# A change to a kernel

A Trainium2 kernel in Tile for eight cores. Each change is traced through the code before it is run; then its result is given, and at the end why.

## The inputs

From the reference program:

~~~python
D_MODEL = 2048
BATCH = 1
SEQ = 256
DEPTH = 1
CHUNK = 64
D_HGRN = D_MODEL // 2
HGRN_HEAD_DIM = 128
HGRN_HEADS = D_HGRN // HGRN_HEAD_DIM
D_POOL = D_MODEL - D_HGRN
POOL_WINDOWS = (2, 4, 8, 16)
N_POOL_GROUPS = len(POOL_WINDOWS)
POOL_GROUP_DIM = D_POOL // N_POOL_GROUPS
D_IN = 4 * D_HGRN + D_POOL
D_FF = 5632
RMS_EPS = 1e-6
kernel_name = "hymba_style_hgrn2_pool_macaron_block"
_drawn_inputs = setup_float32
def setup_float32(seed: int = 0) -> dict:
    key = jax.random.key(0)
    ks = jax.random.split(key, 20)
    n = jax.random.normal
    def gain(k, d):
        return 1.0 + 0.02 * n(k, (DEPTH, d), jnp.float32)
    return {
        "x": n(ks[0], (BATCH, SEQ, D_MODEL), jnp.float32),
        "ffn1_pre_g": gain(ks[1], D_MODEL),
        "ffn1_w_gate": n(ks[2], (DEPTH, D_MODEL, D_FF), jnp.float32) * D_MODEL ** -0.5,
        "ffn1_w_up": n(ks[3], (DEPTH, D_MODEL, D_FF), jnp.float32) * D_MODEL ** -0.5,
        "ffn1_w_down": n(ks[4], (DEPTH, D_FF, D_MODEL), jnp.float32) * D_FF ** -0.5,
        "ffn1_post_g": gain(ks[5], D_MODEL),
        "mix_pre_g": gain(ks[6], D_MODEL),
        "w_in": n(ks[7], (DEPTH, D_MODEL, D_IN), jnp.float32) * D_MODEL ** -0.5,
        "hgrn_lb_logits": n(ks[8], (DEPTH + 1, D_HGRN), jnp.float32),
        "hgrn_g_norm": gain(ks[9], HGRN_HEAD_DIM),
        "w_pool": n(ks[10], (DEPTH, N_POOL_GROUPS, POOL_GROUP_DIM, POOL_GROUP_DIM), jnp.float32) * POOL_GROUP_DIM ** -0.5,
        "pool_scale": gain(ks[11], D_POOL),
        "w_out": n(ks[12], (DEPTH, D_MODEL, D_MODEL), jnp.float32) * D_MODEL ** -0.5,
        "mix_post_g": gain(ks[13], D_MODEL),
        "ffn2_pre_g": gain(ks[14], D_MODEL),
        "ffn2_w_gate": n(ks[15], (DEPTH, D_MODEL, D_FF), jnp.float32) * D_MODEL ** -0.5,
        "ffn2_w_up": n(ks[16], (DEPTH, D_MODEL, D_FF), jnp.float32) * D_MODEL ** -0.5,
        "ffn2_w_down": n(ks[17], (DEPTH, D_FF, D_MODEL), jnp.float32) * D_FF ** -0.5,
        "ffn2_post_g": gain(ks[18], D_MODEL),
    }
def setup_float32(seed=0):
    import zlib
    import numpy as np
    out = dict(_drawn_inputs(seed))
    spreads = {}
    factors = {'ffn1_pre_g': 3.28,
     'ffn1_post_g': 4.731,
     'hgrn_g_norm': 24.148,
     'pool_scale': 18.369,
     'mix_post_g': 10.977,
     'ffn2_pre_g': 18.521,
     'ffn2_post_g': 35.168}
    for name, (base, spread) in spreads.items():
        noise = np.random.default_rng([zlib.crc32(name.encode()), seed]).standard_normal(out[name].shape)
        drawn = base * np.exp(spread * noise) if base else spread * noise
        out[name] = __import__('jax').numpy.asarray(drawn.astype(out[name].dtype))
    for name, factor in factors.items():
        out[name] = (out[name] * factor).astype(out[name].dtype)
    return out
def setup_inputs():
    return {k: jnp.asarray(v).astype(jnp.bfloat16) for k, v in setup_float32(0).items()}
~~~

## The kernel

This version passes the check below. Parts that the changes do not touch are left out, as marked.

~~~python
import numpy as np
import ml_dtypes
from contextlib import ExitStack
import concourse.tile as tile
import concourse.bass as bass
from concourse import mybir
BF = mybir.dt.bfloat16
F32 = mybir.dt.float32
ALU = mybir.AluOpType
ACT = mybir.ActivationFunctionType
ENG = mybir.EngineType
GROUPS = [list(range(8))]
EPS = 1e-6
POOL_W = (2, 4, 8, 16)
def input_shard_spec():
    ax = ("core_a", "core_b", "hbm")
    return {
        "ffn1_w_gate": (None, None, ax),
        "ffn1_w_up": (None, None, ax),
        "ffn1_w_down": (None, ax, None),
        "ffn2_w_gate": (None, None, ax),
        "ffn2_w_up": (None, None, ax),
# ... lines 23 to 36 left out
    for lv in range(7):
# ... lines 38 to 46 left out
        ss = np.arange(2 * n)[:, None]
# ... lines 48 to 53 left out
C_MASK, C_SEL = 256, 128
C_N = 256 + 1024
class Sched:
    def __init__(self):
        self.free = dict(T=0.0, V=0.0, A=0.0, G=0.0, N=0.0)
        self.now = 0.0
        self.q = []
        self.n = 0
        self.flags = {}
        self.parked = {}
    def spawn(self, gen, prio, at=0.0):
        self.n += 1
        th = [gen, prio, self.n, None, at]
        self.step(th, None)
    def step(self, th, val):
# ... lines 69 to 78 left out
        else:
            th[3], th[4] = req
            self.q.append(th)
    def set(self, key, t):
        self.flags[key] = t
        for th in self.parked.pop(key, ()):
            th[3], th[4] = "N", max(self.now, t)
            self.q.append(th)
    def run(self):
        while self.q:
            best = min(self.q, key=lambda th: (max(th[4], self.free[th[3]]), th[1], th[2]))
            self.q.remove(best)
            self.now = max(self.now, best[4], self.free[best[3]])
            self.cur = best[1]
            if best[3] == "T":
                gap = self.now - self.free["T"]
                if gap > 0.6:
                    self.filler(int(0.6 * gap / 0.27))
            self.step(best, self.now)
        assert not self.parked, list(self.parked)
def kernel(tc, ins, outs):
# ... lines 100 to 105 left out
    V, A, G, T, D = nc.vector, nc.scalar, nc.gpsimd, nc.tensor, nc.sync
    with ExitStack() as es:
        wp = es.enter_context(tc.tile_pool(name="w", bufs=1))
        sp = es.enter_context(tc.tile_pool(name="s", bufs=1))
        tp = es.enter_context(tc.tile_pool(name="t", bufs=2))
        px = tc.tile_pool(name="x", bufs=1)
        xp = px.__enter__()
        pp = es.enter_context(tc.tile_pool(name="ps", bufs=8, space=bass.MemoryType.PSUM))
        def bank(shape, dt=F32):
            return pp.tile(shape, dt, name="bank", tag="bank")
        gu = wp.tile([128, 16, 1408], BF, name="gu")
        wd = wp.tile([128, 6, 2048], BF, name="wd")
        win = wp.tile([128, 16, 768], BF, name="win")
        wo = wp.tile([128, 2, 2048], BF, name="wo")
        xb = [xp.tile([128, 2048], BF, name=f"xb{h}") for h in range(2)]
        cst = sp.tile([128, C_N], BF, name="cst")
        ident = cst[:, 0:128]
        gp16 = sp.tile([16, 128], BF, name="gp16")
        ones = sp.tile([128, 128], F32, name="ones")
        g5 = sp.tile([8, 4, 256], BF, name="g5")
        xsb = sp.tile([128, 2, 256], BF, name="xsb")
        lbl = sp.tile([2, 128], BF, name="lbl")
        gnb = sp.tile([128, 128], BF, name="gnb")
        gp2 = sp.tile([128, 256], BF, name="gp2")
        psc = sp.tile([1, 128], BF, name="psc")
        ptm = sp.tile([128, 3, 128], BF, name="ptm")
        wpl = sp.tile([128, 2, 128], BF, name="wpl")
        paced = []
        def load(o, i, depth=None):
            ins_ = D.dma_start(out=o, in_=i)
            if depth and len(paced) >= depth:
                tc.add_manual_dep(
                    ins_.ins,
                    paced[-depth].ins.name,
                    mybir.DependencyInfo(mybir.DependencyClass.Sync, mybir.DependencyReason.DATA),
                    reason="pace",
                )
            paced.append(ins_)
        def load_gu(n, k0, k1, depth=None):
            for k in range(k0, k1):
                for j, w in enumerate(("gate", "up")):
                    src = ins[f"ffn{n}_w_{w}"][0].rearrange("(k p) f -> p k f", p=128)
                    load(gu[:, k, j * 704 : (j + 1) * 704], src[:, k], depth)
        wd2 = win[:].rearrange("p k f -> p (k f)").rearrange("p (r f) -> p r f", r=8)
        def load_wd2(depth=None):
            src = ins["ffn2_w_down"][0].rearrange("(r q) f -> r q f", r=8)
            for c in range(3):
                p = 96 if c == 2 else 128
                sc = src[:, 256 * c : 256 * c + 2 * p].rearrange("r (p k) f -> p r (k f)", k=2)
                for r in range(0, 8, 2):
                    load(wd2[0:p, r : r + 2, c * 512 : (c + 1) * 512], sc[:, r : r + 2], depth)
        wv = ins["w_in"][0].rearrange("(k p) c -> p k c", p=128)
        def load_win(depth, i):
            o, n, c0 = ((0, 128, pid * 128 + 1024), (128, 128, pid * 128), (256, 128, pid * 128 + 2048), (384, 128, pid * 128 + 3072), (512, 256, grp * 256 + 4096))[i]
            for k in range(0, 16, 4):
                load(win[:, k : k + 4, o : o + n], wv[:, k : k + 4, bass.ds(c0, n)], depth)
        def load_wo(depth):
            for c in range(2):
                for j in range(2):
                    load(wo[:, j, c * 1024 : (c + 1) * 1024], ins["w_out"][0][bass.ds(pid * 128 + j * 1024, 128), c * 1024 : (c + 1) * 1024], depth)
        a2a = [sp.tile([128, 8, 256], BF, name=f"a2a{h}") for h in range(2)]
        ag = [sp.tile([128, 8, 256], BF, name=f"ag{h}") for h in range(2)]
        rtok = [sp.tile([128, 8, 1], F32, name=f"rtok{h}") for h in range(2)]
        sst = [sp.tile([128, 8, 1], F32, name=f"sst{h}") for h in range(2)]
        x2f = a2a
        hag = [[wd[:, h * 3 + c].rearrange("p (r f) -> p r f", r=8) for c in range(3)] for h in range(2)]
        cc = es.enter_context(
            tc.collective(replica_groups=GROUPS, shared_outs=[t[:] for t in a2a + ag + rtok + sst + [wd]], sems=20)
        )
        keys = [(kind, st, h) for st in range(2) for h in range(2) for kind in ("a", "g")]
        keys += [(kind, h) for kind in ("r", "x", "h0", "h1", "h2", "y") for h in range(2)]
        semof = dict(zip(keys, cc.sems))
        A.dma_start(out=gp16[:], in_=ins["ffn1_pre_g"][0].rearrange("(k p) -> k p", p=128))
        A.dma_start(out=cst[:, 0:256], in_=cst_d[:, 0:256])
        A.dma_start(out=lbl[:], in_=ins["hgrn_lb_logits"][:, :])
        A.dma_start(out=psc[:], in_=ins["pool_scale"][:, :])
        for c in range(2):
            load(xb[0][:, c * 1024 : (c + 1) * 1024], ins["x"][0, 0:128, c * 1024 : (c + 1) * 1024])
        load_gu(1, 0, 4)
        load(xb[1][:], ins["x"][0, 128:256])
        load_gu(1, 4, 9)
        pid = D.partition_id()
        grp = nc.s_assert_within(pid >> 1, 0, 3)
        load_gu(1, 9, 10)
        load(ones[:], ones_d[:, :])
        load_gu(1, 10, 11)
        for h in range(2):
            xv = ins["x"][0][bass.ds(pid * 16 + h * 128, 16), :].rearrange("t (b c) -> b t c", b=8)
            load(xsb[:, h], xv)
            load_gu(1, 11 + h, 12 + h)
        for i, nm in enumerate(("ffn1_post_g", "mix_pre_g", "mix_post_g", "ffn2_pre_g")):
            load(g5[:, i], ins[nm][0].rearrange("(b c) -> b c", b=8))
            if i % 2:
                load_gu(1, 13 + i // 2, 14 + i // 2)
        load_gu(1, 15, 16)
        wd1 = ins["ffn1_w_down"][0]
        for k in range(6):
            p = 128 if k < 5 else 64
            load(wd[0:p, k], wd1[k * 128 : k * 128 + p], 4)
            if k == 3:
                load(gnb[:], ins["hgrn_g_norm"][:].partition_broadcast(128))
        load_win(4, 0)
        load_win(4, 1)
        load_win(4, 2)
        load_win(4, 3)
        load(cst[:, 256:], cst_d[:, 256:])
        load_win(3, 4)
        load(gp2[:], ins["ffn2_post_g"][0][bass.ds(pid * 256, 256)].partition_broadcast(128))
        load(ptm[:].rearrange("p a b -> p (a b)"), pt_d[:, :, :].rearrange("g p c -> (g p) c")[bass.ds(pid * 128, 128), :])
        load(wpl[:], ins["w_pool"][0, 0].rearrange("(j p) d -> p j d", p=128))
        load_wo(2)
        eps4 = sp.tile([128, 1], F32, name="eps4")
        mhalf = sp.tile([128, 1], F32, name="mhalf")
        gall = sp.tile([128, 4, 256], BF, name="gall")
        gT = sp.tile([128, 16], F32, name="gT")
        xT1 = [xp.tile([128, 16, 128], BF, name=f"xT1_{h}") for h in range(2)]
        ff = [sp.tile([128, 64 >> lv, 4], F32, name=f"ff{lv}") for lv in range(7)]
        hh = [sp.tile([128, 768], BF, name=f"hh{h}") for h in range(2)]
        stt4 = [sp.tile([128, 2, 4], F32, name=f"stt4{h}") for h in range(2)]
        warm = sp.tile([128, 512], BF, name="warm")
# ... lines 226 to 228 left out
        mix = {}
        S = Sched()
        LAT = 0.2
        def op(eng, ready, dur, fn):
            now = yield (eng, ready)
            fn()
            S.free[eng] = now + dur
            return now + dur + LAT
        def mm(n):
            return n / 1950.0
        def v1(n):
            return 0.075 + n * 1.04e-3
        def v2(n):
            return 0.075 + n * 0.52e-3
        def ac(n):
            return 0.09 + n * 0.83e-3
        def gp(n):
            return 0.12 + n * 2.0e-3
        def either(ready, n, fv, fa):
            if max(S.free["A"], ready) <= max(S.free["V"], ready):
                t = yield from op("A", ready, ac(n), fa)
            else:
                t = yield from op("V", ready, v1(n), fv)
            return t
        def copy_any(ready, n, o, i):
            t = yield from either(ready, n, lambda: V.tensor_copy(o, i), lambda: A.copy(o, i))
            return t
        def rms_pow(ready, ms_ap, scale, eps, r, n=1):
            v = tp.tile([128, n], F32, name=f"rv{n}")
            t = yield from op(
                "V", ready, v1(n), lambda: V.tensor_scalar(out=v[:], in0=ms_ap, scalar1=scale, scalar2=eps, op0=ALU.mult, op1=ALU.add)
            )
            m = mhalf[:] if n == 1 else mhalf[:].to_broadcast([128, n])
            t = yield from op("G", t, 0.45 + 2e-3 * n, lambda: G.tensor_tensor(out=r, in0=v[:], in1=m, op=ALU.pow))
            return t
        def x_prep(h, ready):
            for q in range(4):
                yield from x_quad(h, q, ready[q // 2])
        def x_quad(h, q, ready):
            box = {}
            def f():
                box["ps"] = bank([128, 4, 128], BF)
                for j in range(4):
                    kt = q * 4 + j
                    T.transpose(box["ps"][:, j], xb[h][:, kt * 128 : (kt + 1) * 128], ident)
            t = yield from op("T", ready, 4 * mm(128), f)
            def fv():
                V.tensor_tensor(
                    out=xT1[h][:, q * 4 : q * 4 + 4],
                    in0=box["ps"][:],
                    in1=gT[:, q * 4 : q * 4 + 4].unsqueeze(2).to_broadcast([128, 4, 128]),
                    op=ALU.mult,
                )
            def fa():
                for j in range(4):
                    kt = q * 4 + j
                    A.activation(xT1[h][:, kt], box["ps"][:, j], ACT.Copy, scale=gT[:, kt : kt + 1])
            S.spawn(x_evac(h, q, t, fv, fa), h - 4)
        def x_evac(h, q, t, fv, fa):
            yield ("flag", "gT")
            t = max(t, S.now)
            if q % 2 == 0:
                t = yield from op("V", t, v1(512), fv)
            else:
                t = yield from op("A", t, 4 * ac(128), fa)
            S.set(("xT", h, q), t)
        def x_stats(h, ready):
            junk = tp.tile([128, 2048], BF, name="ysb")
            ss = sp.tile([128, 1], F32, name=f"ss0{h}")
            t = yield from op("A", ready, ac(2048), lambda: A.activation(junk[:], xb[h][:], ACT.Square, accum_out=ss[:]))
            r = sp.tile([128, 1], F32, name=f"r0{h}")
            t = yield from rms_pow(t, ss[:], 1.0 / 2048, EPS, r[:])
            S.set(("r", 0, h), t)
            mix["r", 0, h] = r[:]
        CW = (256, 256, 192)
        def ffn(st, h, lhs, k_major):
            banks = [None] * 3
            def gmm(k, c):
                if banks[c] is None:
                    banks[c] = bank([128, 512])
                w = CW[c]
                T.matmul(
                    banks[c][:, 0 : 2 * w].rearrange("p (a b) -> p a b", a=2),
                    lhsT=lhs(k),
                    rhs=gu[:, k].rearrange("p (a b) -> p a b", a=2)[:, :, c * 256 : c * 256 + w],
                    start=k == 0,
                    stop=k == 15,
                )
            hT = tp.tile([128, 6, 128], BF, name="hT")
            if st == 0:
                kk = 16 if k_major else 8
                order = [(k, c) for k in range(kk) for c in range(3)]
                order += [(k, c) for c in range(3) for k in range(kk, 16)]
            else:
                order = [(k, c) for c in range(3) for k in range(16)]
                if k_major:
                    order = [(k, c) for k in range(16) for c in range(3)]
            seen = set()
            for k, c in order:
                if st == 0 and c == 0 and k % 4 == 0:
                    yield ("flag", ("xT", h, k // 4))
                t = yield from op("T", arr["gu", st, k], mm(2 * CW[c]), lambda: gmm(k, c))
                if k == 15:
                    S.spawn(h_chunk(st, h, c, banks[c], hT, t), h - 4)
            S.set(("gu done", st, h), t)
            if st == 2:
                yield from down2(h)
                return
            y = tp.tile([128, 2048], BF, name="ysb")
            boxes = [{} for _ in range(4)]
            def dmm(c, k):
                if k == 0:
                    boxes[c]["b"] = bank([128, 512])
                T.matmul(boxes[c]["b"][:], lhsT=hT[:, k], rhs=wd[:, k, c * 512 : (c + 1) * 512], start=k == 0, stop=k == 5)
            order = [(c, k) for c in range(4) for k in range(6)]
            if (st, h) == (0, 0):
                order = [(c, k) for k in range(6) for c in range(4)]
            if h == 1:
                order = [(c, k) for k0, k1 in ((0, 4), (4, 6)) for c in (0, 1) for k in range(k0, k1)] + order[12:]
            for c, k in order:
                if c < 2 and k % 2 == 0:
                    yield ("flag", ("hT", st, h, k // 2))
                t = yield from op("T", arr["wd", st, k], mm(512), lambda: dmm(c, k))
                if k == 5:
                    S.spawn(evac(st, h, c, y, boxes[c]["b"], t), h - 4)
            yield from c_send(st, h, y)
        def down2(h):
            box = {}
            def dmm(c, r):
                if c == 0 and r == 0:
                    box["b"] = bank([128, 256])
                p = CW[c] // 2
                for j in range(2):
                    T.matmul(
                        box["b"][:],
                        lhsT=hag[h][c][0:p, r, j * 128 : (j + 1) * 128],
                        rhs=wd2[0:p, r, c * 512 + j * 256 : c * 512 + (j + 1) * 256],
                        start=c == 0 and r == 0 and j == 0,
                        stop=c == 2 and r == 7 and j == 1,
                    )
            for c in range(3):
                yield ("flag", ("hT", 2, h, c))
                for r in range(8):
                    t = yield from op("T", arr["wd", 2, c], 2 * mm(256), lambda: dmm(c, r))
            S.spawn(final(h, box["b"], t), h - 6)
        def final(h, b, t):
            ss = sp.tile([128, 1], F32, name=f"ssy{h}")
            yg = sp.tile([128, 256], BF, name=f"ygb{h}")
            junk = tp.tile([128, 256], BF, name="jk")
            tv = yield from op("V", t, v1(256), lambda: V.tensor_tensor(out=yg[:], in0=b[:], in1=gp2[:], op=ALU.mult))
            ta = yield from op("A", t, ac(256) + 0.1, lambda: A.activation(junk[:], b[:], ACT.Square, accum_out=ss[:]))
            incs = []
            def f1():
                incs.append(cc.remote_dma_broadcast_einops(ag[h][:], yg[:], remote_sem=semof["y", h], repeat="R p f -> S p R f"))
            def f2():
                incs.append(cc.remote_dma_broadcast_einops(sst[h][:], ss[:], remote_sem=semof["y", h], repeat="R p f -> S p R f"))
                cc.wait_inc(semof["y", h], sum(incs), acquire=[ag[h][:], sst[h][:]])
            yield from op("G", tv, 0.3, f1)
            t = yield from op("G", ta, 0.3, f2)
            t = t + 2.3
            s1 = sp.tile([128, 1], F32, name=f"s1{h}")
            rr = sp.tile([128, 1], F32, name=f"rr{h}")
            t = yield from op(
                "V", t, 0.1, lambda: V.tensor_reduce(out=s1[:], in_=sst[h][:, :, 0], axis=mybir.AxisListType.X, op=ALU.add)
            )
            if h == 1:
                rt = sp.tile([128, 1], F32, name="rt")
                t = yield from op("A", t, 0.1, lambda: A.activation(rt[:], s1[:], ACT.Sqrt, scale=4.0 / 2048, bias=eps4[:]))
                t = yield from op("V", t, 0.08, lambda: V.reciprocal(rr[:], rt[:]))
            else:
                t = yield from rms_pow(t, s1[:], 4.0 / 2048, 4.0 * EPS, rr[:])
            yf = ag[h][:].rearrange("p r c -> p (r c)")
            xf = x2f[h][:].rearrange("p r c -> p (r c)")
            xo = tp.tile([128, 2048], BF, name="ysb")
            ys = tp.tile([128, 2048], BF, name="ysb") if h else None
            rows = slice(h * 128, (h + 1) * 128)
            def stt(e, lo, hi):
                e.scalar_tensor_tensor(out=xo[:, lo:hi], in0=yf[:, lo:hi], scalar=rr[:], in1=xf[:, lo:hi], op0=ALU.mult, op1=ALU.add)
            def put(lo, hi):
                D.dma_start(out=out[0, rows, lo:hi], in_=xo[:, lo:hi])
            if h == 0:
                for lo in range(0, 2048, 512):
                    yield from op("V", t, v1(512), lambda: stt(V, lo, lo + 512))
                    yield from op("N", S.now, 0, lambda: None)
                put(0, 2048)
                return
            def piece(e, lo, hi):
                if e != "S":
                    ta = yield from op("A", t, ac(hi - lo), lambda: A.activation(ys[:, lo:hi], yf[:, lo:hi], ACT.Copy, scale=rr[:]))
                    eng, fd = (V, v2) if e == "V" else (G, gp)
                    yield from op(
                        e, ta, fd(hi - lo), lambda: eng.tensor_tensor(out=xo[:, lo:hi], in0=ys[:, lo:hi], in1=xf[:, lo:hi], op=ALU.add)
                    )
                else:
                    yield from op("V", t, v1(hi - lo), lambda: stt(V, lo, hi))
                yield from op("N", S.now, 0, lambda: put(lo, hi))
            for e, lo, hi in (("G", 896, 1280), ("V", 1280, 1664), ("V", 1664, 2048), ("S", 0, 896)):
                S.spawn(piece(e, lo, hi), -6)
        def evac(st, h, c, y, b, t):
            if c == 3:
                t = yield from op("A", t, ac(512), lambda: A.copy(y[:, 1536:2048], b[:]))
            else:
                t = yield from copy_any(t, 512, y[:, c * 512 : (c + 1) * 512], b[:])
            S.set(("y", st, h, c), t)
        def h_chunk(st, h, c, b, hT, t):
            w, o = CW[c], c * 256
            sg = tp.tile([128, 256], BF, name="sg")
# ... lines 436 to 448 left out
            def f():
                box["ps"] = bank([128, 2, 128], BF)
                for j in range(2):
                    cols = hh[h][:, o + j : o + w : 2] if st == 2 else hh[h][:, o + j * 128 : o + (j + 1) * 128]
                    T.transpose(box["ps"][0:p, j], cols, ident)
            t = yield from op("T", t, 2 * mm(128), f)
            if st == 2:
                hs = sp.tile([128, 2, 128], BF, name=f"hs{h}{c}")
                t = yield from copy_any(t, 256, hs[0:p], box["ps"][0:p])
                def fsend():
                    sem = semof[f"h{c}", h]
                    dst = hag[h][c][0:p]
                    inc = cc.remote_dma_broadcast_einops(
                        dst, hs[0:p].rearrange("p a b -> p (a b)"), remote_sem=sem, repeat="R p f -> S p R f"
                    )
                    cc.wait_inc(sem, inc, acquire=[dst])
# ... lines 465 to 471 left out
            if (st, h, c) == (2, 1, 2):
                dz = sp.tile([128, 1], F32, name="dz")
                yield from op("A", S.now + 2.0, 1.3, lambda: A.activation(dz[:], eps4[:], ACT.Sqrt))
        def c_send(st, h, y):
            total = 0
            for c in range(4):
                yield ("flag", ("y", st, h, c))
                if c == 0:
                    continue
                b0 = 0 if c == 1 else 2 * c
                piece = a2a[h][b0 * 16 : (c + 1) * 32]
                src = y[:, b0 * 256 : (c + 1) * 512].rearrange("p (b c) -> p b c", c=256)
                def f():
                    return cc.remote_dma_broadcast_einops(
                        piece, src, remote_sem=semof["a", st, h], rearrange="R (S p) b c -> S (b p) R c"
                    )
                incs = []
                t = yield from op("G", S.now, 0.3, lambda: incs.append(f()))
                total += incs[0]
            cc.wait_inc(semof["a", st, h], total, acquire=[a2a[h][:]])
            S.spawn(chain(st, h, S.now + {(0, 0): 2.8, (0, 1): 4.2, (1, 0): 2.6, (1, 1): 2.9}[st, h]), h - 6)
        def c_gather(st, h, o, i, t, pat="R p f -> S p R f", **kw):
            def f():
                inc = cc.remote_dma_broadcast_einops(o, i, remote_sem=semof["g", st, h], repeat=pat, **kw)
                cc.wait_inc(semof["g", st, h], inc, acquire=[o])
            t = yield from op("G", t, 0.1, f)
            return t + 2.4
        def chain(st, h, t):
            a, half = a2a[h], st != 1
            box = {}
            def fs():
                box["s"] = bank([128, 256])
                for i in range(8):
                    T.matmul(box["s"][:], lhsT=ident, rhs=a[:, i], start=i == 0, stop=i == 7)
            t3 = yield from op("T", t, 8 * mm(256), fs)
            s3 = box["s"]
            junk = tp.tile([128, 256], BF, name="jk")
# ... lines 509 to 512 left out
            def f():
                box["b"] = bank([128, 1])
                T.matmul(box["b"][:], lhsT=ones[:], rhs=s4[:, 0:1], start=True, stop=True)
            t = yield from op("T", t, 0.1, f)
            k = 4.0 if half else 1.0
            r = sp.tile([128, 1], F32, name=f"ry{st}{h}")
            t = yield from rms_pow(t, box["b"][:], k, k * EPS, r[:])
            x1 = sp.tile([128, 256], BF if st else F32, name=f"x{st}_{h}")
            def fx():
                V.scalar_tensor_tensor(out=x1[:], in0=box["yg"][:], scalar=r[:], in1=xres[h], op0=ALU.mult, op1=ALU.add)
                xres[h] = x1[:]
            if st == 0:
                yield ("flag", ("side", st, h))
            w = sp.tile([128, 3], F32, name=f"w{h}")
            def fw():
                m = box["mp"]
                V.tensor_scalar(out=w[:, 0:1], in0=m[:, 1:2], scalar1=r[:], scalar2=m[:, 0:1], op0=ALU.mult, op1=ALU.add)
                V.tensor_scalar(out=w[:, 1:2], in0=w[:, 0:1], scalar1=r[:], scalar2=m[:, 2:3], op0=ALU.mult, op1=ALU.add)
            r1 = sp.tile([128, 1], F32, name=f"rx{st}{h}")
            v = tp.tile([128, 1], F32, name="rv1")
            tr = max(t, S.now)
            def fr1():
                t = yield from op("V", max(tr, S.now), 0.33, fw)
                t = yield from op(
                    "V",
                    t - LAT,
                    0.07,
                    lambda: V.tensor_scalar(out=v[:], in0=w[:, 1:2], scalar1=0.0, scalar2=EPS, op0=ALU.max, op1=ALU.add),
                )
                tg = yield from op("G", t, 0.5, lambda: G.tensor_tensor(out=r1[:], in0=v[:], in1=mhalf[:], op=ALU.pow))
                return t, tg, r1
            if st == 0:
                t, tg, _ = yield from fr1()
            xn = tp.tile([128, 256], BF, name="xn")
            xp_ = tp.tile([128, 256], F32, name="xpre") if st == 0 else xn
# ... lines 548 to 557 left out
                    "V", tg, 0.26, lambda: V.tensor_scalar(out=xn[:], in0=xp_[:], scalar1=r1[:], scalar2=None, op0=ALU.mult)
# ... lines 559 to 561 left out
            def ft():
                box["ps"] = bank([128, 2, 128], BF)
                for ct in range(2):
                    T.transpose(box["ps"][:, ct], xn[:, ct * 128 : (ct + 1) * 128], ident)
            t = yield from op("T", t, 2 * mm(128), ft)
            m = tp.tile([128, 16, 2, 8], BF, name="m")
# ... lines 568 to 582 left out
                def fs2():
                    inc = cc.remote_dma_broadcast_einops(
                        x2f[h][:], x1[:], remote_sem=semof["x", h], repeat="R (b t) c -> S (R t) b c", sizes=dict(b=8)
                    )
                    cc.wait_inc(semof["x", h], inc, acquire=[x2f[h][:]])
                mix["x2", h] = fs2
        def chain_r1(st, h, fr1):
            yield ("flag", ("side", st, h))
            _, t, r1 = yield from fr1()
            def f():
                inc = cc.remote_dma_broadcast_einops(
                    rtok[h][:], r1[:], remote_sem=semof["r", h], repeat="R (b t) c -> S (R t) b c", sizes=dict(b=8)
                )
                cc.wait_inc(semof["r", h], inc, acquire=[rtok[h][:]])
            yield ("flag", ("agsent", h))
            t = yield from op("G", max(t, S.now), 0.3, f)
            mix["r", 2, h] = rtok[h][:, 0]
            S.set(("r", 2, h), t + 3.0)
        def chain_side(st, h, s3, t, box, s4):
            box["yg"] = yg = tp.tile([128, 256], F32, name="yg")
            t = yield from op("V", t, v1(256), lambda: V.tensor_tensor(out=yg[:], in0=s3[:], in1=gall[:, 2 * st], op=ALU.mult))
            junk = tp.tile([128, 256], BF, name="jk")
            junk2 = tp.tile([128, 256], BF, name="jk2")
            box["yg2"] = yg2 = tp.tile([128, 256], F32, name="yg2")
# ... lines 607 to 618 left out
            def f():
                box["mp"] = bank([128, 3])
                T.matmul(box["mp"][:], lhsT=ones[:], rhs=s4[:, 1:4], start=True, stop=True)
            tm = yield from op("T", max(ta, tv), 0.1, f)
            S.set(("side", st, h), tm)
        def chain_yg2(st, h, yg, yg2, t):
            t = yield from op("G", t, gp(256), lambda: G.tensor_tensor(out=yg2[:], in0=yg[:], in1=gall[:, 2 * st + 1], op=ALU.mult))
            S.set(("yg2", st, h), t)
        def make_xg(st, h, x, t):
            w = sp.tile([128, 256], F32, name=f"xg{h}")
            junk = tp.tile([128, 256], BF, name="jk3")
            yield from op(
                "A", t, ac(256) + 0.1, lambda: A.activation(junk[:], x, ACT.Square, accum_out=stt4[h][:, st % 2, 3:4])
            )
            t = yield from op("G", t, gp(256), lambda: G.tensor_tensor(out=w[:], in0=x, in1=gall[:, 2 * st + 1], op=ALU.mult))
            xg[h] = w
            w2 = sp.tile([128, 256], F32, name=f"gx{h}")
            t = yield from op("G", t, gp(256), lambda: G.tensor_tensor(out=w2[:], in0=x, in1=gall[:, 2 * st], op=ALU.mult))
            gx[h] = w2
            S.set(("xg", st, h), t)
        def lhs_ag(h):
            def f(k):
                b, ct = k // 2, k % 2
                return ag[h][:].rearrange("p r (t j) -> p (r t) j", j=16)[:, :, ct * 8 + b]
            return f
# ... lines 644 to 656 left out
        def setup_g(t):
            box = {}
            def f():
                box["g"] = bank([128, 16], BF)
                T.transpose(box["g"][:], gp16[:], ident[0:16, 0:16])
            t = yield from op("T", t, 0.05, f)
            t = yield from op("V", t, 0.1, lambda: V.tensor_copy(gT[:], box["g"][:]))
            S.set("gT", t)
        def setup1(t):
            for i0, i1 in ((0, 2), (2, 4)):
                box = {}
                def f():
                    box["b"] = bank([128, (i1 - i0) * 256])
                    T.matmul(
                        box["b"][:], lhsT=cst[0:8, C_SEL : C_SEL + 128], rhs=g5[:, i0:i1].rearrange("p a b -> p (a b)"), start=True, stop=True
                    )
                t1 = yield from op("T", t, mm(512), f)
                yield from copy_any(t1, 512, gall[:, i0:i1].rearrange("p a b -> p (a b)"), box["b"][:])
            t1 = S.now
            for h in range(2):
                S.spawn(make_xg(0, h, xsb[:, h], t1), 3)
            S.set("setup1", S.now + 1)
        def setup2(t):
            box = {}
            def f():
                box["l"] = bank([128, 2], BF)
                T.transpose(box["l"][:], lbl[:], ident[0:2, 0:2])
                box["p"] = bank([128, 1])
                T.matmul(box["p"][:], lhsT=psc[:], rhs=cst[0:1, C_SEL : C_SEL + 1], start=True, stop=True)
            t = yield from op("T", t, 0.2, f)
            l = sp.tile([128, 2], F32, name="l")
            d = sp.tile([128, 1], F32, name="ld")
            B = sp.tile([128, 1], F32, name="Bc")
            Ac = sp.tile([128, 1], F32, name="Ac")
            nB = sp.tile([128, 1], F32, name="nB")
            pscT = sp.tile([128, 1], F32, name="pscT")
            def f1():
                V.tensor_copy(l[:], box["l"][:])
                V.tensor_copy(pscT[:], box["p"][:])
                V.tensor_tensor(out=d[:], in0=l[:, 0:1], in1=l[:, 1:2], op=ALU.subtract)
            t = yield from op("V", t, 0.4, f1)
            t = yield from op("A", t, 0.2, lambda: A.activation(d[:], d[:], ACT.Tanh, scale=0.5))
            def f2():
                V.tensor_scalar(out=B[:], in0=d[:], scalar1=-0.25, scalar2=0.25, op0=ALU.mult, op1=ALU.add)
                V.tensor_scalar(out=Ac[:], in0=d[:], scalar1=0.25, scalar2=0.75, op0=ALU.mult, op1=ALU.add)
                V.tensor_scalar(out=nB[:], in0=d[:], scalar1=0.25, scalar2=-0.25, op0=ALU.mult, op1=ALU.add)
            t = yield from op("V", t, 0.4, f2)
            mix.update(A=Ac, B=B, nB=nB, psc=pscT)
            S.set("setup2", t)
        def filler(n):
            fb = bank([128, 512])
            for _ in range(n):
                T.matmul(fb[:], lhsT=warm[:, 0:128], rhs=warm[:], start=True, stop=True)
        def mt(shape, dt, name):
            return mix["pool"].tile(shape, dt, name=name)
# ... lines 712 to 714 left out
            def f(k):
                if k == 0:
                    box["b"] = bank([128, n])
                w = win[:, k, o : o + n]
                if token_major:
                    T.matmul(box["b"][:], lhsT=lhs(k), rhs=w, start=k == 0, stop=k == 15)
                else:
                    T.matmul(box["b"][:], lhsT=w, rhs=lhs(k), start=k == 0, stop=k == 15)
# ... lines 723 to 725 left out
        def m_prod(h, fb, t):
            th = mt([128, 128], F32, "th")
            t = yield from op("A", t, ac(128), lambda: A.activation(th[:], fb[:], ACT.Tanh, scale=0.5))
            kT = mt([128, 128], BF, "kT")
            t = yield from op(
                "V",
                t,
                v1(128) + 0.05,
                lambda: V.tensor_scalar(
                    out=ff[0][:, :, 1:3],
                    in0=th[:].rearrange("p (b s) -> p b s", s=2),
                    scalar1=mix["B"][:],
                    scalar2=mix["A"][:],
                    op0=ALU.mult,
                    op1=ALU.add,
                ),
            )
            tk = yield from op(
                "A", t - 0.3, ac(128), lambda: A.activation(kT[:], th[:], ACT.Identity, scale=mix["nB"][:], bias=mix["B"][:])
            )
            mix["kT", h] = kT
            def fe():
                for lv in range(6):
                    src = ff[lv][:].rearrange("p (b s) x -> p b s x", s=2)
                    V.tensor_tensor(out=ff[lv + 1][:, :, 1:3], in0=src[:, :, :, 1], in1=src[:, :, :, 2], op=ALU.mult)
            te = yield from op("V", t - LAT, 0.65, fe)
            S.spawn(m_side(h, kT, mix["ks", h], 2, 6 if h else 7, max(tk, te), "k"), h - 2)
            yield ("flag", ("qb", h))
            qb = mix["qb", h]
            qT = mt([128, 128], BF, "qT")
            qp = mix["qp", h]
            tq = max(te, S.now)
            yield from op("A", tq, ac(128), lambda: A.copy(qT[:], qb[:]))
            mix["qT", h] = qT
            t = yield from op(
                "V",
                S.now,
                v1(128) + 0.05,
                lambda: V.tensor_tensor(
                    out=qp[:, 0].rearrange("p (b s) -> p b s", s=2),
                    in0=ff[0][:, :, 1:3],
                    in1=qb[:].rearrange("p (b s) -> p b s", s=2),
                    op=ALU.mult,
                ),
            )
            yield from m_side(h, qp[:, 0], qp[:, 1:], 0, 7 if h else 6, t, "q")
        def m_side(h, first, rest, x0, n, t, key):
            src = first[:]
            for lv in range(n):
                m = 1 << lv
                dst = rest[:, lv]
                def f(e):
                    e.tensor_tensor(
                        out=dst.rearrange("p (b s m) -> p b s m", s=2, m=m),
                        in0=src.rearrange("p (b s m) -> p b s m", s=2, m=m),
                        in1=ff[lv][:, :, x0 : x0 + 2].unsqueeze(3).to_broadcast([128, 64 // m, 2, m]),
                        op=ALU.mult,
                    )
                if max(t, S.free["V"]) + 0.25 <= max(t, S.free["G"]) + 0.5:
                    t = yield from op("V", t - LAT + 0.12, v1(128), lambda: f(V))
                else:
                    t = yield from op("G", t, gp(128), lambda: f(G))
                src = dst
            S.set(("side" + key, h), t)
            if h == 0 and key == "k":
                yield from m_state(h, t)
        def m_state(h, t):
            box = {}
            def f():
                box["b"] = bank([128, 128], BF)
                T.transpose(box["b"][:], mix["ks", h][:, 6], ident)
            t = yield from op("T", t, mm(128), f)
            klt = mt([128, 128], BF, "klt")
            t = yield from op("A", t, ac(128), lambda: A.copy(klt[:], box["b"][:]))
            yield ("flag", ("v", h))
            def f2():
                box["c"] = bank([128, 128])
                T.matmul(box["c"][:], lhsT=klt[:], rhs=mix["v", h][:], start=True, stop=True)
            t = yield from op("T", t, mm(128), f2)
            stt = sp.tile([128, 128], BF, name="state")
# ... lines 806 to 808 left out
        def m_v(h, b, t):
            v = mt([128, 128], BF, "v")
            t1 = yield from op("A", t, ac(128), lambda: A.copy(v[:], b[:]))
            mix["v", h] = v
            S.set(("v", h), t1)
        def m_g(h, b, t):
            gs = mt([128, 128], F32, "gs")
            t1 = yield from op("A", t, ac(128), lambda: A.activation(gs[:], b[:], ACT.Silu))
            t1 = yield from op("G", max(t1, arr["gnb"]), gp(128), lambda: G.tensor_tensor(out=gs[:], in0=gs[:], in1=gnb[:], op=ALU.mult))
            mix["gs", h] = gs
            S.set(("gs", h), t1)
        def m_u(h, t):
            ub, t1 = yield from proj(h, 512, 256, True, t)
            S.spawn(m_pool(h, ub, t1), h - 2)
        def m_pool(h, b, t):
            u = sp.tile([128, 256], BF, name=f"u{h}")
# ... lines 825 to 830 left out
            def f1():
                box["p"] = bank([128, 2, 128])
                for c in range(2):
                    T.matmul(box["p"][:, c], lhsT=u[:, c * 128 : (c + 1) * 128], rhs=ptm[:, h], start=True, stop=h == 0)
                    if h == 1:
                        T.matmul(box["p"][:, c], lhsT=mix["u", 0][:, c * 128 : (c + 1) * 128], rhs=ptm[:, 2], start=False, stop=True)
# ... lines 837 to 839 left out
            def f2():
                box["y"] = bank([128, 128])
                for c in range(2):
                    T.matmul(box["y"][:], lhsT=wpl[:, c], rhs=pl[:, c], start=c == 0, stop=c == 1)
# ... lines 844 to 847 left out
        def mixer(h):
# ... lines 849 to 870 left out
            for j in (0, 1):
                box = {}
                def f():
                    box["g"] = bank([128, 4, 128])
                    for i in range(4):
                        lv = j * 4 + i
                        if lv < 7:
                            kl = ks[:, lv - 1] if lv else mix["kT", h][:]
                            T.matmul(box["g"][:, i], lhsT=kl, rhs=qp[:, lv], start=True, stop=True)
                        else:
                            T.matmul(box["g"][:, i], lhsT=mix["kT", h][:], rhs=mix["qT", h][:], start=True, stop=True)
                t1 = yield from op("T", t, 4 * mm(128), f)
                tt[j] = yield from op(
# ... lines 884 to 886 left out
                    lambda: V.tensor_tensor(
                        out=Sm[:, j * 4 : j * 4 + 4].rearrange("p a b -> p (a b)"),
                        in0=box["g"][:].rearrange("p a b -> p (a b)"),
                        in1=cst[:, C_MASK + j * 512 : C_MASK + (j + 1) * 512],
                        op=ALU.mult,
                    ),
                )
            yield ("flag", ("v", h))
            if h == 1:
                yield ("flag", "state")
            v = mix["v", h]
            def fo(j):
                if j == 0:
                    box["o"] = bank([128, 128])
                    if h == 1:
                        T.matmul(box["o"][:], lhsT=qp[:, 7], rhs=mix["state"][:], start=True, stop=False)
                for lv in range(j * 4, j * 4 + 4):
                    T.matmul(box["o"][:], lhsT=Sm[:, lv], rhs=v[:], start=(lv == 0 and h == 0), stop=lv == 7)
            for j in range(2):
                t = yield from op("T", tt[j], 5 * mm(128), lambda: fo(j))
            ob = box["o"]
            junk = mt([128, 128], BF, "jo")
            sso = mt([128, 1], F32, "sso")
            t = yield from op("A", t, ac(128) + 0.1, lambda: A.activation(junk[:], ob[:], ACT.Square, accum_out=sso[:]))
            ro = sp.tile([128, 1], F32, name=f"ro{h}")
            t = yield from rms_pow(t, sso[:], 1.0 / 128, EPS, ro[:])
            yr = mt([128, 128], BF, "yr")
            yield ("flag", ("gs", h))
            t = yield from op(
                "V",
                t,
                v1(128),
                lambda: V.scalar_tensor_tensor(out=yr[:], in0=ob[:], scalar=ro[:], in1=mix["gs", h][:], op0=ALU.mult, op1=ALU.mult),
            )
            def ft():
                box["t"] = bank([128, 128], BF)
                T.transpose(box["t"][:], yr[:], ident)
            t = yield from op("T", t, mm(128), ft)
            t = yield from op("V", t, v1(128), lambda: V.tensor_copy(oT[:, 0], box["t"][:]))
            yield ("flag", ("pool", h))
            t = max(t, S.now)
            y = tp.tile([128, 2048], BF, name="ysb")
            for c in range(4):
                def fw(j):
                    if j == 1:
                        box["w"] = bank([128, 512])
                    T.matmul(box["w"][:], lhsT=oT[:, j], rhs=wo[:, j, c * 512 : (c + 1) * 512], start=j == 1, stop=j == 0)
                for j in (1, 0):
                    t1 = yield from op("T", max(t, arr["wo"]), mm(512), lambda: fw(j))
                S.spawn(evac(1, h, c, y, box["w"], t1), h - 4)
            yield from c_send(1, h, y)
        def late_loads():
            yield ("flag", ("gu done", 0, 1))
            load_gu(2, 0, 16, 4)
            px.__exit__(None, None, None)
            mix["pool"] = es.enter_context(tc.tile_pool(name="m", bufs=2, reuse_waits="tile"))
            S.set("mpool", S.now)
            yield ("flag", ("u", 1))
            load_wd2(3)
        def half_thread(h):
            yield from ffn(0, h, lambda k: xT1[h][:, k], h == 0)
            S.spawn(mixer(h), h - 2)
            yield ("flag", ("ag", 1, h))
            yield from ffn(2, h, lhs_ag(h), h == 0)
        arr = {}
        for k in range(16):
            arr["gu", 0, k] = 5.2 + 1.092 * k + (1.6 if k >= 4 else 0) + (0.8 if k >= 10 else 0)
            arr["gu", 2, k] = 59.3 + 1.5 * k
        for k, t in enumerate((25.9, 27.5, 29.3, 31.0, 32.7, 33.5)):
            arr["wd", 0, k] = t
        for c, t in enumerate((87.0, 90.5, 94.0)):
            arr["wd", 2, c] = t
        for o, t in ((0, 36.4), (128, 40.5), (256, 43.7), (384, 46.6), (512, 53.0)):
            arr["win", o] = t
        arr["gnb"] = 40.0
        arr["wo"] = 58.0
        with tc.manual_schedule(engines={ENG.PE, ENG.DVE, ENG.Activation, ENG.Pool, ENG.SP}):
            setup0()
            S.free["T"] = 2.8
            S.filler = filler
            S.spawn(setup_g(3.3), -1)
            S.spawn(x_prep(0, (3.3, 4.1)), 0)
            S.spawn(x_prep(1, (10.05, 10.05)), 1)
            S.spawn(x_stats(0, 6.5), 2)
            S.spawn(x_stats(1, 11.5), 2)
            S.spawn(setup1(22.2), -1)
            S.spawn(setup2(23.2), -1)
            for h in range(2):
                S.spawn(half_thread(h), h)
            S.spawn(late_loads(), 2)
            S.run()
~~~

## The check

Each version is built for the chip and then run in the instruction-level simulator with its race detector on. The run must end, and the outputs must be finite and agree with the reference within bounds. A version can fail by a data race, a semaphore race, a deadlock, NaN or inf, wrong values, a read of memory that it has not written, or a refusal by the build. The simulator fills memory that was never written with NaN and refuses most reads of bytes that still belong to an earlier tile. Tile gives a tile its slot at its first write; tiles of one tag take their slots in the order in which the code first writes them, while other ready work may be reordered; a deadlock over slots is found when the kernel is built.

## Change 1, to the kernel above

~~~diff
--- before.py
+++ after.py
@@ -181,9 +181,8 @@
         A.dma_start(out=psc[:], in_=ins["pool_scale"][:, :])
         for c in range(2):
             load(xb[0][:, c * 1024 : (c + 1) * 1024], ins["x"][0, 0:128, c * 1024 : (c + 1) * 1024])
-        load_gu(1, 0, 4)
         load(xb[1][:], ins["x"][0, 128:256])
-        load_gu(1, 4, 9)
+        load_gu(1, 0, 9)
         pid = D.partition_id()
         grp = nc.s_assert_within(pid >> 1, 0, 3)
         load_gu(1, 9, 10)
@@ -199,9 +198,9 @@
                 load_gu(1, 13 + i // 2, 14 + i // 2)
         load_gu(1, 15, 16)
         wd1 = ins["ffn1_w_down"][0]
-        for k in range(6):
+        for k, c0, c1 in [(k, 0, 2048) for k in range(4)] + [(k, c, c + 1024) for c in (0, 1024) for k in (4, 5)]:
             p = 128 if k < 5 else 64
-            load(wd[0:p, k], wd1[k * 128 : k * 128 + p], 4)
+            load(wd[0:p, k, c0:c1], wd1[k * 128 : k * 128 + p, c0:c1], 4)
             if k == 3:
                 load(gnb[:], ins["hgrn_g_norm"][:].partition_broadcast(128))
         load_win(4, 0)
@@ -261,6 +260,11 @@
             m = mhalf[:] if n == 1 else mhalf[:].to_broadcast([128, n])
             t = yield from op("G", t, 0.45 + 2e-3 * n, lambda: G.tensor_tensor(out=r, in0=v[:], in1=m, op=ALU.pow))
             return t
+        def rms_pool(t, ms_ap, eps, r):
+            t = yield from op(
+                "G", t, 0.5, lambda: G.tensor_scalar(out=r, in0=ms_ap, scalar1=eps, scalar2=-0.5, op0=ALU.add, op1=ALU.pow)
+            )
+            return t
         def x_prep(h, ready):
             for q in range(4):
                 yield from x_quad(h, q, ready[q // 2])
@@ -295,9 +299,9 @@
         def x_stats(h, ready):
             junk = tp.tile([128, 2048], BF, name="ysb")
             ss = sp.tile([128, 1], F32, name=f"ss0{h}")
-            t = yield from op("A", ready, ac(2048), lambda: A.activation(junk[:], xb[h][:], ACT.Square, accum_out=ss[:]))
+            t = yield from op("A", ready, ac(2048), lambda: A.activation(junk[:], xb[h][:], ACT.Square, scale=2048**-0.5, accum_out=ss[:]))
             r = sp.tile([128, 1], F32, name=f"r0{h}")
-            t = yield from rms_pow(t, ss[:], 1.0 / 2048, EPS, r[:])
+            t = yield from rms_pool(t, ss[:], EPS, r[:])
             S.set(("r", 0, h), t)
             mix["r", 0, h] = r[:]
         CW = (256, 256, 192)
@@ -342,13 +346,13 @@
                 T.matmul(boxes[c]["b"][:], lhsT=hT[:, k], rhs=wd[:, k, c * 512 : (c + 1) * 512], start=k == 0, stop=k == 5)
             order = [(c, k) for c in range(4) for k in range(6)]
             if (st, h) == (0, 0):
-                order = [(c, k) for k in range(6) for c in range(4)]
+                order = [(c, k) for k in range(4) for c in range(4)] + [(c, k) for c in range(4) for k in (4, 5)]
             if h == 1:
                 order = [(c, k) for k0, k1 in ((0, 4), (4, 6)) for c in (0, 1) for k in range(k0, k1)] + order[12:]
             for c, k in order:
                 if c < 2 and k % 2 == 0:
                     yield ("flag", ("hT", st, h, k // 2))
-                t = yield from op("T", arr["wd", st, k], mm(512), lambda: dmm(c, k))
+                t = yield from op("T", arr["wd", 0, k if k < 4 else 4 + c // 2], mm(512), lambda: dmm(c, k))
                 if k == 5:
                     S.spawn(evac(st, h, c, y, boxes[c]["b"], t), h - 4)
             yield from c_send(st, h, y)
@@ -368,6 +372,8 @@
                     )
             for c in range(3):
                 yield ("flag", ("hT", 2, h, c))
+                if h == 0 and c == 2:
+                    yield ("flag", ("gu done", 2, 1))
                 for r in range(8):
                     t = yield from op("T", arr["wd", 2, c], 2 * mm(256), lambda: dmm(c, r))
             S.spawn(final(h, box["b"], t), h - 6)
@@ -744,17 +750,14 @@
                 "A", t - 0.3, ac(128), lambda: A.activation(kT[:], th[:], ACT.Identity, scale=mix["nB"][:], bias=mix["B"][:])
             )
             mix["kT", h] = kT
-            def fe():
-                for lv in range(6):
-                    src = ff[lv][:].rearrange("p (b s) x -> p b s x", s=2)
-                    V.tensor_tensor(out=ff[lv + 1][:, :, 1:3], in0=src[:, :, :, 1], in1=src[:, :, :, 2], op=ALU.mult)
-            te = yield from op("V", t - LAT, 0.65, fe)
-            S.spawn(m_side(h, kT, mix["ks", h], 2, 6 if h else 7, max(tk, te), "k"), h - 2)
+            S.set(("ff", h, 0), t - LAT + 0.1)
+            S.spawn(m_ends(h, t), h - 2.2)
+            S.spawn(m_side(h, kT, mix["ks", h], 2, 6 if h else 7, max(tk, t), "k"), h - 2.1)
             yield ("flag", ("qb", h))
             qb = mix["qb", h]
             qT = mt([128, 128], BF, "qT")
             qp = mix["qp", h]
-            tq = max(te, S.now)
+            tq = S.now
             yield from op("A", tq, ac(128), lambda: A.copy(qT[:], qb[:]))
             mix["qT", h] = qT
             t = yield from op(
@@ -769,6 +772,16 @@
                 ),
             )
             yield from m_side(h, qp[:, 0], qp[:, 1:], 0, 7 if h else 6, t, "q")
+        def m_ends(h, t):
+            for lv in range(6):
+                src = ff[lv][:].rearrange("p (b s) x -> p b s x", s=2)
+                t = yield from op(
+                    "V",
+                    t - LAT + 0.12,
+                    0.08 + (32 >> lv) * 2e-3,
+                    lambda: V.tensor_tensor(out=ff[lv + 1][:, :, 1:3], in0=src[:, :, :, 1], in1=src[:, :, :, 2], op=ALU.mult),
+                )
+                S.set(("ff", h, lv + 1), t - LAT + 0.1)
         def m_side(h, first, rest, x0, n, t, key):
             src = first[:]
             for lv in range(n):
@@ -781,7 +794,9 @@
                         in1=ff[lv][:, :, x0 : x0 + 2].unsqueeze(3).to_broadcast([128, 64 // m, 2, m]),
                         op=ALU.mult,
                     )
-                if max(t, S.free["V"]) + 0.25 <= max(t, S.free["G"]) + 0.5:
+                yield ("flag", ("ff", h, lv))
+                t = max(t, S.now)
+                if key == "q" or lv < 2:
                     t = yield from op("V", t - LAT + 0.12, v1(128), lambda: f(V))
                 else:
                     t = yield from op("G", t, gp(128), lambda: f(G))
@@ -907,9 +922,9 @@
             ob = box["o"]
             junk = mt([128, 128], BF, "jo")
             sso = mt([128, 1], F32, "sso")
-            t = yield from op("A", t, ac(128) + 0.1, lambda: A.activation(junk[:], ob[:], ACT.Square, accum_out=sso[:]))
+            t = yield from op("A", t, ac(128) + 0.1, lambda: A.activation(junk[:], ob[:], ACT.Square, scale=128**-0.5, accum_out=sso[:]))
             ro = sp.tile([128, 1], F32, name=f"ro{h}")
-            t = yield from rms_pow(t, sso[:], 1.0 / 128, EPS, ro[:])
+            t = yield from rms_pool(t, sso[:], EPS, ro[:])
             yr = mt([128, 128], BF, "yr")
             yield ("flag", ("gs", h))
             t = yield from op(
@@ -950,9 +965,9 @@
             yield from ffn(2, h, lhs_ag(h), h == 0)
         arr = {}
         for k in range(16):
-            arr["gu", 0, k] = 5.2 + 1.092 * k + (1.6 if k >= 4 else 0) + (0.8 if k >= 10 else 0)
+            arr["gu", 0, k] = 6.8 + 1.092 * k + (0.8 if k >= 10 else 0)
             arr["gu", 2, k] = 59.3 + 1.5 * k
-        for k, t in enumerate((25.9, 27.5, 29.3, 31.0, 32.7, 33.5)):
+        for k, t in enumerate((25.9, 27.5, 29.3, 31.0, 32.3, 33.6)):
             arr["wd", 0, k] = t
         for c, t in enumerate((87.0, 90.5, 94.0)):
             arr["wd", 2, c] = t
@@ -966,9 +981,9 @@
             S.filler = filler
             S.spawn(setup_g(3.3), -1)
             S.spawn(x_prep(0, (3.3, 4.1)), 0)
-            S.spawn(x_prep(1, (10.05, 10.05)), 1)
+            S.spawn(x_prep(1, (5.6, 5.6)), 1)
             S.spawn(x_stats(0, 6.5), 2)
-            S.spawn(x_stats(1, 11.5), 2)
+            S.spawn(x_stats(1, 7.5), 2)
             S.spawn(setup1(22.2), -1)
             S.spawn(setup2(23.2), -1)
             for h in range(2):
~~~

### Trace

1. The diff in order.
 - Loads: `xb[1]` is issued ahead of all gate/up loads, and `load_gu(1, 0, 9)` merges two calls.
 - `wd` loads: rows k=4,5 are cut into two column halves.
 - New `rms_pool` on GpSimd, used in `x_stats` and `mixer`. The Square activations gain a `scale`.
 - `ffn(0,0)`: down order changed and `arr["wd", 0, …]` reindexed.
 - `down2(0)`: extra flag `("gu done", 2, 1)` before c=2.
 - `m_prod`: `fe` becomes thread `m_ends` with flags `("ff", h, lv)`. `m_side` waits on them and picks its engine by a fixed rule.
 - `arr` times and spawn times for `x_prep(1)` and `x_stats(1)`.

2. Loads. `load_gu(1,0,9)` covers k=0..8, and the calls that follow still cover 9, 10, 11, 12, 13, 14 and 15, so all 16 slices are written. The `wd` list is (0..3, 0, 2048), (4,0,1024), (5,0,1024), (4,1024,2048), (5,1024,2048). k=5 uses p=64 and source rows 640..703 of the 704-row shard. k==3 occurs once, so `gnb` is loaded once. Every element read by `dmm` is written: c=0,1 read columns 0..1023 and c=2,3 the rest. The added depth-4 pacing edges point only backwards, to older loads.

3. Earlier x work. Does `x_prep(1)` at 5.6 exhaust the eight banks? At about 6.8 the live tiles may be four quads of h=1, three gate/up banks of h=0 and soon three of h=1, ten in all. A ninth first write waits for an older quad to be evacuated. Those evacuations need only `gT` and their own transposes, both already ahead. `setup_g` has priority -1 and ready time 3.3, so `gT` comes long before. On ScalarE, `x_evac` has priority -3 for h=1 against 2 for `x_stats`, and `x_stats` itself needs only `xb`. TensorE stalls briefly; no cycle forms.

4. `rms_pool`. `accum_out` with scale 2048**-0.5 sums (x·s)², which is sum x²/2048. The GpSimd op then gives (ms+1e-6)^-0.5. The old path multiplied by 1/2048, added EPS and raised to -0.5 through `mhalf`; the value agrees. For the mixer 128**-0.5 replaces 1/128 likewise. Both operands are [128,1] F32 in SBUF, which GpSimd may access, and the kernel already runs `ALU.pow` on GpSimd. The float immediates keep scale legal on ScalarE. `junk` changes magnitude but is not read. Fewer `rv1` tiles are made, so that tag sees less pressure.

5. Down order of `ffn(0,0)`. The trips are (0,0),(1,0),(2,0),(3,0),(0,1)…(3,3), then (0,4),(0,5),(1,4),(1,5),(2,4),(2,5),(3,4),(3,5). Each bank gets k=0 first with `start`, then 1..5 with `stop` at 5. Four banks are open, one group per bank, so no zero region is shared. The flags `("hT",0,0,0..2)` are awaited at c<2 with k=0,2,4; c=2,3 with k=4 come after c=0 with k=4, so each `hT` write precedes its reads. The index 4 + c // 2 is 4 or 5, and both entries exist. Only st=0 reaches this line, because st=2 returns first. Banks close earlier than before for c=0,1,2.

6. The flag in `down2(0)`. Could it deadlock? `("gu done", 2, 1)` is set by `half_thread(1)` after its last gate/up matmul. That thread needs `("ag", 1, 1)`, reached from `mixer(1)` and the chain, which wait on nothing in `down2(0)` or `final(0)`. Its gate/up needs three banks and the `h_chunk` transposes one more, beside the one held by `box["b"]`: about five. No thread waits on `final(0)`. All cores run the same order, so remote sends stay matched. The accumulation group in `box["b"]` stays open meanwhile, but in its own bank, so no `first_mm` elsewhere clears its bits, which the Trainium skill states work per bank and quadrant.

7. Does the delay disturb `ysb`? `final(0)` starts after 16 matmuls at priority 0. `final(1)` needs `("hT", 2, 1, 2)`, a remote gather later, and then its own matmuls. So `xo` of h=0 is first written before the two tiles of h=1, and its `put` follows it. The second tile of h=1 waits for that store to finish, with no return dependence.

8. `m_ends`. `S.set(("ff", h, 0))` follows the emitted write of `ff[0]`. For lv=0..5 the op writes `ff[lv+1][:, :, 1:3]` and then sets `("ff", h, lv+1)`, so keys 0..6 all get set. `m_side` with n=7 asks for 0..6, with n=6 for 0..5. Every read of `ff[lv]` is therefore emitted after its write in this half, and Tile adds the wait between VectorE and GpSimd. The `f` closure uses `lv`, `src` and `dst` before the loop moves on. The columns 0 and 3 of `ff` are set up in `setup0`, which is left out.

9. `ff` is shared by both halves. Could `m_prod(1)` overwrite `ff[0]` before a read of h=0 is emitted? Nothing names that order except scheduler time. The h=0 "k" side takes two VectorE levels at about 0.33 µs and five GpSimd levels at about 0.58 µs, near 3.5 µs. The "q" side takes six levels, near 2 µs, after `qb`. The second half's down matmuls follow the first's by at least 4 µs, and its chain starts 4.2 after its send against 2.8. The projection adds about 1 µs. The gap is about 5 µs or more, so the reads come first by the model. `mixer` and `proj` are partly left out, so the margin is not exact; GpSimd load could narrow it.

10. `tq = S.now` and `max(tk, t)` change only model times. `kT` is written before `m_side` is spawned, and `qT` reads `qb` after its flag. `th`, `kT` and `qT` are allocated as before.

11. Weighing: coverage, operands, groups and flags close. The riskiest access is the h=0 read of `ff[lv]` on GpSimd against the h=1 rewrite. `yield ("flag", ("ff", h, lv))` orders each read after its own half's write, and the time gap of the two halves keeps it ahead of the rewrite. If that gap failed, wrong values would follow. The forecast is a pass.

Verdict before the run: it passes the check (chance of passing: 77 in 100).

### Result

The version was refused by the build.

~~~text
AssertionError: tensor_scalar on nc.gpsimd: op0=add and op1=pow must each be one of bypass, add, subtract, mult, max, min, is_equal, is_gt, is_ge, is_le, is_lt, the Pool engine's TENSOR_SCALAR op set (neuron-cc: NCC_IXCG966 "Instruction engine check failed (Pool)"; a bit-vector op pair is a Vector-engine-only form there, NCC_IBIR766). not_equal and the bit-vector ops run on nc.vector.tensor_scalar; divide, pow, mod and abs_max on neither engine's tensor_scalar
~~~

## Trying a fix

The assertion refuses a GpSimd `tensor_scalar` whose `op0=add` is permitted but whose `op1=pow` is outside the Pool set, and it adds that pow is on neither engine's `tensor_scalar`. Change 1 brought this in with `rms_pool`, which writes `scalar1=eps, scalar2=-0.5, op0=ALU.add, op1=ALU.pow`. Both of its callers, `x_stats` and `mixer`, use that form. Step 4 cites pow already running on GpSimd, but the printed uses are `G.tensor_tensor` against `mhalf`, another instruction. A repair has to supply (ms + eps)^-0.5 on GpSimd in permitted forms: an add by `tensor_scalar`, then pow by `tensor_tensor` against `mhalf[:]`, which is [128, 1] as `r` is. Mending the helper cures both callers; moving to VectorE would not help with pow, and returning to `rms_pow` would undo the change's shift to one engine.

~~~diff
--- before.py
+++ after.py
@@ -262,7 +262,8 @@
             return t
         def rms_pool(t, ms_ap, eps, r):
-            t = yield from op(
-                "G", t, 0.5, lambda: G.tensor_scalar(out=r, in0=ms_ap, scalar1=eps, scalar2=-0.5, op0=ALU.add, op1=ALU.pow)
-            )
+            def f():
+                G.tensor_scalar(out=r, in0=ms_ap, scalar1=eps, scalar2=None, op0=ALU.add)
+                G.tensor_tensor(out=r, in0=r, in1=mhalf[:], op=ALU.pow)
+            t = yield from op("G", t, 0.62, f)
             return t
         def x_prep(h, ready):
~~~

Add is in the listed set and the pow form is already built elsewhere, so the refusal goes. The second instruction rewrites `r` in place with the same partitions and one element each, and Tile orders it after the first; no slot is added. The modelled time grows by 0.12, which could shift emission order. The larger risk is what the refusal hid: bank pressure from the early `x_prep(1)`, and `ff` shared by both halves without a flag. Neither looks likely to fail. Chance of passing: 77 in 100.

The patched version passed the check.

The patched version builds and passes, so the two-instruction form is accepted and its values agree; it was not run on a chip. The exponent rests on left-out lines, where `mhalf` is filled; `rms_pow` read the same tile before. The patch removes the refused instruction and adds the data dependence between add and pow. It gives up the fusion into one instruction and keeps the step on GpSimd. The helper serves both callers, so no other printed place needs mending.

## Why change 1 failed

The rule comes from the build's message: each op of a `tensor_scalar` must be in the set of that instruction on that engine, whatever another instruction there accepts. Before the change the kernel kept to it: `rms_pow` and `fr1` did the multiply, maximum and add in VectorE `tensor_scalar` calls and spent a separate GpSimd `tensor_tensor` on `pow`, with the exponent read from `mhalf`.

On a chip. The build refuses this version, so no program exists and nothing reaches a chip.

The trace in hindsight. Step 4 went wrong. It checked dtype, shape and memory, then took legality from "the kernel already runs `ALU.pow` on GpSimd", which carries an op over from one instruction to another. The printed code gave the cue: `mhalf` is kept as a tensor and serves as the exponent in both old `pow` calls, although an immediate -0.5 in a `tensor_scalar` would have done if that instruction took `pow`. The exact op list could be read only in the message. Step 11 then counted the operands as closed, spent its doubt on `ff`, named no instruction form as a risk and forecast a pass, which was wrong.

Step 9 named a possible fault, the h=1 rewrite of `ff` ahead of h=0 reads. The patched version keeps those lines unaltered and passed, so the suspicion did not show there. Step 9's time estimates remain rough.

To carry over. When a change writes a `tensor_scalar` or gives one a new op or engine, check each of its ops against the set allowed for that instruction on that engine; `pow` in a GpSimd `tensor_tensor` does not make `pow` legal in `tensor_scalar`.
